# Ordering of the Q/K head-norm pipeline across PE, ACT and DVE, with the `qk_norm` semaphore seeded at start

A Trainium2 kernel in raw Bass, reviewed for correctness before it was run.

## The reference

~~~python
import jax, jax.numpy as jnp
from jax import lax
import numpy as np
D_MODEL = 1024
BATCH = 1
SEQ = 512
DEPTH = 2
DEC_BATCH = 1
DEC_SEQ = 32
PAST_LEN = 256
CHUNK = 64
A_PAST_CHUNKS = 8
N_HEADS_A = 8
HEAD_DIM_A = 64
REL_MIN = -(CHUNK - 1)
REL_MAX = 2 * CHUNK
N_REL = REL_MAX - REL_MIN + 1
N_HEADS_B = 4
HEAD_K_B = 64
HEAD_V_B = 128
GATE_RANK = 16
GATE_NORM = 16.0
CONV_W = 31
D_FF = 4 * D_MODEL
N_AB_LAYERS = (DEPTH + 1) // 2
N_C_LAYERS = DEPTH // 2
EPS = 1e-6
WA = N_HEADS_A * HEAD_DIM_A
KB = N_HEADS_B * HEAD_K_B
VB = N_HEADS_B * HEAD_V_B
P_AB = 3 * WA + 2 * KB + 2 * VB + GATE_RANK
kernel_name = "chunk_band_gla_conformer_hybrid_step"
def rms_norm(x, g):
    xf = x.astype(jnp.float32)
    y = xf * lax.rsqrt(jnp.mean(xf * xf, axis=-1, keepdims=True) + EPS)
    return (y * g.astype(jnp.float32)).astype(x.dtype)
def layer_norm(x, g, b):
    xf = x.astype(jnp.float32)
    mu = jnp.mean(xf, axis=-1, keepdims=True)
    var = jnp.mean(jnp.square(xf - mu), axis=-1, keepdims=True)
    y = (xf - mu) * lax.rsqrt(var + EPS)
    return (y * g.astype(jnp.float32) + b.astype(jnp.float32)).astype(x.dtype)
def ab_project(xn, w_in, q_g, k_g, gate_w, gate_b):
    B, T, _ = xn.shape
    h = xn @ w_in
    o = np.cumsum([0, WA, WA, WA, KB, KB, VB, VB, GATE_RANK])
    qa, ka, va, qb, kb, vb, gb, lr = [h[..., o[n]:o[n + 1]] for n in range(8)]
    qa = rms_norm(qa.reshape(B, T, N_HEADS_A, HEAD_DIM_A), q_g)
    ka = rms_norm(ka.reshape(B, T, N_HEADS_A, HEAD_DIM_A), k_g)
    va = va.reshape(B, T, N_HEADS_A, HEAD_DIM_A)
    qb = qb.reshape(B, T, N_HEADS_B, HEAD_K_B) * (HEAD_K_B ** -0.5)
    kb = kb.reshape(B, T, N_HEADS_B, HEAD_K_B)
    vb = vb.reshape(B, T, N_HEADS_B, HEAD_V_B)
    gb = gb.reshape(B, T, N_HEADS_B, HEAD_V_B)
    logit = (lr @ gate_w + gate_b).astype(jnp.float32)
    la = (jax.nn.log_sigmoid(logit) / GATE_NORM).reshape(B, T, N_HEADS_B, HEAD_K_B)
    return qa, ka, va, qb, kb, vb, gb, la
def rel_bias(table, dist):
    idx = jnp.clip(dist, REL_MIN, REL_MAX) - REL_MIN
    return table[:, idx]
def attend(q, k, v, bias, valid=None):
    s = jnp.einsum('bqhd,bkhd->bhqk', q, k).astype(jnp.float32) * (HEAD_DIM_A ** -0.5)
    s = s + bias.astype(jnp.float32)[None]
    if valid is not None:
        s = jnp.where(valid, s, -1e30)
    p = jax.nn.softmax(s, axis=-1).astype(v.dtype)
    return jnp.einsum('bhqk,bkhd->bqhd', p, v)
def band_attn_prompt(q, k, v, table):
    B, S, H, dh = q.shape
    nc = S // CHUNK
    pad = A_PAST_CHUNKS * CHUNK
    band = pad + CHUNK
    kp = jnp.pad(k, ((0, 0), (pad, 0), (0, 0), (0, 0)))
    vp = jnp.pad(v, ((0, 0), (pad, 0), (0, 0), (0, 0)))
    qc = q.reshape(B, nc, CHUNK, H, dh).swapaxes(0, 1)
    r = jnp.arange(band)
    i = jnp.arange(CHUNK)
    bias = rel_bias(table, (pad + i)[:, None] - r[None, :])
    def one_chunk(args):
        c, qb = args
        kb = lax.dynamic_slice_in_dim(kp, c * CHUNK, band, axis=1)
        vb = lax.dynamic_slice_in_dim(vp, c * CHUNK, band, axis=1)
        valid = (c * CHUNK - pad + r) >= 0
        return attend(qb, kb, vb, bias, valid[None, None, None, :])
    out = lax.map(one_chunk, (jnp.arange(nc), qc))
    return out.swapaxes(0, 1).reshape(B, S, H, dh)
def band_attn_sample(q, k_new, v_new, ck, cv, table):
    T = q.shape[1]
    Lc = ck.shape[1]
    kk = jnp.concatenate([ck.astype(k_new.dtype), k_new], axis=1)
    vv = jnp.concatenate([cv.astype(v_new.dtype), v_new], axis=1)
    qpos = PAST_LEN + jnp.arange(T)
    kpos = jnp.concatenate([PAST_LEN - Lc + jnp.arange(Lc), PAST_LEN + jnp.arange(T)])
    bias = rel_bias(table, qpos[:, None] - kpos[None, :])
    return attend(q, kk, vv, bias)
def gla_chunk(S, inp):
    q, k, v, la = inp
    q = q.astype(jnp.float32)
    k = k.astype(jnp.float32)
    v = v.astype(jnp.float32)
    T = q.shape[1]
    b = jnp.cumsum(la, axis=1)
    causal = jnp.tril(jnp.ones((T, T), dtype=bool))
    diff = b[:, :, None] - b[:, None, :]
    decay = jnp.exp(jnp.where(causal[None, :, :, None, None], diff, -jnp.inf))
    attn = jnp.einsum('bihd,bjhd,bijhd->bhij', q, k, decay)
    o = jnp.einsum('bhij,bjhv->bihv', attn, v) + jnp.einsum('bihd,bhdv->bihv', q * jnp.exp(b), S)
    b_last = b[:, -1]
    S_new = jnp.exp(b_last)[..., None] * S + jnp.einsum(
        'bjhd,bjhv->bhdv', k * jnp.exp(b_last[:, None] - b), v)
    return S_new, o
def gla_prompt(q, k, v, la):
    B, S, H, dk = q.shape
    nc = S // CHUNK
    def to_chunks(a):
        return a.reshape(B, nc, CHUNK, H, a.shape[-1]).swapaxes(0, 1)
    S0 = jnp.zeros((B, H, dk, HEAD_V_B), jnp.float32)
    S_fin, o = lax.scan(gla_chunk, S0, (to_chunks(q), to_chunks(k), to_chunks(v), to_chunks(la)))
    return o.swapaxes(0, 1).reshape(B, S, H, HEAD_V_B), S_fin
def ab_merge(oa, ob, gb, onorm_g, w_out):
    B, T = oa.shape[:2]
    ob = rms_norm(ob.astype(gb.dtype), onorm_g) * jax.nn.silu(gb)
    cat = jnp.concatenate([oa.reshape(B, T, WA), ob.reshape(B, T, VB).astype(oa.dtype)], axis=-1)
    return cat @ w_out
def conv_module(xn, buf, w1, b1, w_dw, b_dw, ln_g, ln_b, w2, b2):
    u = xn @ w1 + b1
    u = u[..., :D_MODEL] * jax.nn.sigmoid(u[..., D_MODEL:])
    full = jnp.concatenate([buf.astype(u.dtype), u], axis=1)
    y = lax.conv_general_dilated(full, w_dw.astype(full.dtype)[:, None, :], window_strides=(1,),
                                 padding='VALID', dimension_numbers=('NWC', 'WIO', 'NWC'),
                                 feature_group_count=D_MODEL) + b_dw
    y = jax.nn.silu(layer_norm(y, ln_g, ln_b))
    return y @ w2 + b2, full[:, -(CONV_W - 1):]
def ffn(xn, w_up, w_down):
    return jnp.square(jax.nn.relu(xn @ w_up)) @ w_down
def setup_inputs(seed: int = 0) -> dict:
    key = jax.random.key(seed)
    ks = jax.random.split(key, 32)
    def nrm(k, shape, scale):
        return jax.random.normal(k, shape, jnp.float32) * scale
    la_len = min(A_PAST_CHUNKS * CHUNK, PAST_LEN)
    return {
        "x_prompt": nrm(ks[0], (BATCH, SEQ, D_MODEL), 1.0),
        "x_sample": nrm(ks[1], (DEC_BATCH, DEC_SEQ, D_MODEL), 1.0),
        "cache_a_k": nrm(ks[2], (N_AB_LAYERS, DEC_BATCH, la_len, N_HEADS_A, HEAD_DIM_A), 1.0),
        "cache_a_v": nrm(ks[3], (N_AB_LAYERS, DEC_BATCH, la_len, N_HEADS_A, HEAD_DIM_A), 1.0),
        "state_b": nrm(ks[4], (N_AB_LAYERS, DEC_BATCH, N_HEADS_B, HEAD_K_B, HEAD_V_B), 0.5),
        "cache_c": nrm(ks[5], (N_C_LAYERS, DEC_BATCH, CONV_W - 1, D_MODEL), 0.5),
        "norm_mix_g": 1.0 + nrm(ks[6], (DEPTH, D_MODEL), 0.02),
        "norm_ffn_g": 1.0 + nrm(ks[7], (DEPTH, D_MODEL), 0.02),
        "w_in_ab": nrm(ks[8], (N_AB_LAYERS, D_MODEL, P_AB), D_MODEL ** -0.5),
        "a_q_norm_g": 1.0 + nrm(ks[9], (N_AB_LAYERS, HEAD_DIM_A), 0.02),
        "a_k_norm_g": 1.0 + nrm(ks[10], (N_AB_LAYERS, HEAD_DIM_A), 0.02),
        "a_rel_bias": nrm(ks[11], (N_AB_LAYERS, N_HEADS_A, N_REL), 0.5),
        "b_gate_w_up": nrm(ks[12], (N_AB_LAYERS, GATE_RANK, KB), GATE_RANK ** -0.5),
        "b_gate_b": nrm(ks[13], (N_AB_LAYERS, KB), 0.1),
        "b_out_norm_g": 1.0 + nrm(ks[14], (N_AB_LAYERS, HEAD_V_B), 0.02),
        "w_out_ab": nrm(ks[15], (N_AB_LAYERS, D_MODEL, D_MODEL), D_MODEL ** -0.5),
        "c_w_pw1": nrm(ks[16], (N_C_LAYERS, D_MODEL, 2 * D_MODEL), D_MODEL ** -0.5),
        "c_b_pw1": nrm(ks[17], (N_C_LAYERS, 2 * D_MODEL), 0.02),
        "c_w_dw": nrm(ks[18], (N_C_LAYERS, CONV_W, D_MODEL), CONV_W ** -0.5),
        "c_b_dw": nrm(ks[19], (N_C_LAYERS, D_MODEL), 0.02),
        "c_ln_g": 1.0 + nrm(ks[20], (N_C_LAYERS, D_MODEL), 0.02),
        "c_ln_b": nrm(ks[21], (N_C_LAYERS, D_MODEL), 0.02),
        "c_w_pw2": nrm(ks[22], (N_C_LAYERS, D_MODEL, D_MODEL), D_MODEL ** -0.5),
        "c_b_pw2": nrm(ks[23], (N_C_LAYERS, D_MODEL), 0.02),
        "w_ffn_up": nrm(ks[24], (DEPTH, D_MODEL, D_FF), D_MODEL ** -0.5),
        "w_ffn_down": nrm(ks[25], (DEPTH, D_FF, D_MODEL), D_FF ** -0.5),
    }
def reference(x_prompt, x_sample, cache_a_k, cache_a_v, state_b, cache_c,
              norm_mix_g, norm_ffn_g, w_in_ab, a_q_norm_g, a_k_norm_g, a_rel_bias,
              b_gate_w_up, b_gate_b, b_out_norm_g, w_out_ab,
              c_w_pw1, c_b_pw1, c_w_dw, c_b_dw, c_ln_g, c_ln_b, c_w_pw2, c_b_pw2,
              w_ffn_up, w_ffn_down):
    xp, xs = x_prompt, x_sample
    akp, avp, aks, avs, sbp, sbs, ccp, ccs = [], [], [], [], [], [], [], []
    for l in range(DEPTH):
        hp = rms_norm(xp, norm_mix_g[l])
        hs = rms_norm(xs, norm_mix_g[l])
        if l % 2 == 0:
            i = l // 2
            proj = (w_in_ab[i], a_q_norm_g[i], a_k_norm_g[i], b_gate_w_up[i], b_gate_b[i])
            qa, ka, va, qb, kb, vb, gb, la = ab_project(hp, *proj)
            oa = band_attn_prompt(qa, ka, va, a_rel_bias[i])
            ob, sb = gla_prompt(qb, kb, vb, la)
            mp = ab_merge(oa, ob, gb, b_out_norm_g[i], w_out_ab[i])
            lp = min(A_PAST_CHUNKS * CHUNK, xp.shape[1])
            akp.append(ka[:, -lp:])
            avp.append(va[:, -lp:])
            sbp.append(sb)
            qa, ka, va, qb, kb, vb, gb, la = ab_project(hs, *proj)
            oa = band_attn_sample(qa, ka, va, cache_a_k[i], cache_a_v[i], a_rel_bias[i])
            sb, ob = gla_chunk(state_b[i].astype(jnp.float32), (qb, kb, vb, la))
            ms = ab_merge(oa, ob, gb, b_out_norm_g[i], w_out_ab[i])
            aks.append(ka)
            avs.append(va)
            sbs.append(sb)
        else:
            j = l // 2
            cp = (c_w_pw1[j], c_b_pw1[j], c_w_dw[j], c_b_dw[j], c_ln_g[j], c_ln_b[j],
                  c_w_pw2[j], c_b_pw2[j])
            zero_buf = jnp.zeros((xp.shape[0], CONV_W - 1, D_MODEL), hp.dtype)
            mp, bp = conv_module(hp, zero_buf, *cp)
            ms, bs = conv_module(hs, cache_c[j], *cp)
            ccp.append(bp)
            ccs.append(bs)
        xp = xp + mp.astype(xp.dtype)
        xs = xs + ms.astype(xs.dtype)
        xp = xp + ffn(rms_norm(xp, norm_ffn_g[l]), w_ffn_up[l], w_ffn_down[l]).astype(xp.dtype)
        xs = xs + ffn(rms_norm(xs, norm_ffn_g[l]), w_ffn_up[l], w_ffn_down[l]).astype(xs.dtype)
    return (xp, xs,
            jnp.stack(akp), jnp.stack(avp), jnp.stack(aks), jnp.stack(avs),
            jnp.stack(sbp), jnp.stack(sbs), jnp.stack(ccp), jnp.stack(ccs))
_drawn_inputs = setup_inputs
def setup_inputs(seed=0):
    import zlib
    import numpy as np
    out = dict(_drawn_inputs(seed))
    spreads = {}
    factors = {'a_q_norm_g': 111.813,
     'b_out_norm_g': 16.531,
     'c_b_dw': 3.75,
     'c_ln_g': 141.157,
     'c_ln_b': 126.556,
     'c_b_pw2': 96.759,
     'norm_ffn_g': 5.043,
     'a_rel_bias': 4.889}
    for name, (base, spread) in spreads.items():
        noise = np.random.default_rng([zlib.crc32(name.encode()), seed]).standard_normal(out[name].shape)
        drawn = base * np.exp(spread * noise) if base else spread * noise
        out[name] = __import__('jax').numpy.asarray(drawn.astype(out[name].dtype))
    for name, factor in factors.items():
        out[name] = (out[name] * factor).astype(out[name].dtype)
    return out
~~~

## The kernel before

This version passed the check below.

Parts that the change does not touch are left out, as marked.

~~~python
from contextlib import ExitStack
import concourse.bass as bass
from concourse import mybir
F32 = mybir.dt.float32
F32R = mybir.dt.float32r
ACT = mybir.ActivationFunctionType
ALU = mybir.AluOpType
AX = mybir.AxisListType
P = 128
D = 1024
KT = D // P
SEQ, DEC = 512, 32
TOK = SEQ + DEC
HALF = TOK // 2
TT = SEQ // P
NF = 4 * D // D
CHUNK = 64
HA, DA = 8, 64
HB, DKB, DVB = 4, 64, 128
PAST = 256
NREL = 192
RANK = 16
CONV = 31
PAD = CONV - 1
CW = SEQ + PAD + DEC
FW = PAD + CW
EPS = 1e-6
NEG = -1e30
# ... lines 29 to 32 left out
U_END = U_FFN1 + 8 * NF
FFN_ORDER = [("up", 0)] + [s for c in range(1, NF) for s in (("up", c), ("down", c - 1))] + [("down", NF - 1)]
X_MIX0, X_CAT, X_FFN0, X_MIX1, X_PW2, X_FFN1 = (8 * n for n in range(6))
V_MIX, V_FFN, V_B1, V_BDW, V_LNG, V_LNB, V_B2, V_GB, V_ON, V_QG, V_KG = 0, 16, 32, 48, 56, 64, 72, 80, 82, 83, 84
V_N = 85
T_Q, T_K, T_V, T_QB, T_KB, T_VB, T_GB = 0, 4, 8, 12, 14, 16, 20
N_PROJ = 24
# ... lines 40 to 43 left out
def hybrid_kernel(nc, x_prompt, x_sample, cache_a_k, cache_a_v, state_b, cache_c, norm_mix_g, norm_ffn_g,
# ... lines 45 to 49 left out
    def sb(stack, name, shape, dt=F32):
        return stack.enter_context(nc.sbuf_tensor(name, shape, dt))
    def sem(name):
        return ctx.enter_context(nc.semaphore(name))
# ... lines 54 to 131 left out
    ps = ctx.enter_context(nc.psum_tensor("ps", [P, 8, 512], F32))
    rel_dram = nc.dram_tensor("rel_scratch", (HA, P, 640), F32, kind="Internal").ap()
# ... lines 134 to 159 left out
    wlr_hi, wlr_lo = sem("wlr_hi"), sem("wlr_lo")
    qk_sq_a, qk_sq_v, qk_ms, qk_std, qk_norm = (sem(n) for n in ("qk_sq_a", "qk_sq_v", "qk_ms", "qk_std", "qk_norm"))
    rel_built, rel_stored, bias_landed, bias_ready = (sem(n) for n in (
        "rel_built", "rel_stored", "bias_landed", "bias_ready"))
# ... lines 164 to 189 left out
    def rows_group(g):
        if g < 15:
            c, kind = g // 3, g % 3
            M = width(c)
# ... lines 194 to 205 left out
    def _(sp):
# ... lines 207 to 221 left out
        def ffn(layer, u0):
            for n, (way, c) in enumerate(FFN_ORDER):
                src = (columns(w_ffn_up[layer], c * D) if way == "up"
                       else columns(w_ffn_down[layer][c * D:(c + 1) * D, :]))
                stream(u0 + 4 * n, 4, src)
        stream(U_IN, 12, columns(w_in_ab[0]), first=True)
        stream(U_OUT, 4, columns(w_out_ab[0]))
        ffn(0, U_FFN0)
        stream(U_PW1, 8, columns(c_w_pw1[0]))
        stream(U_PW2, 4, columns(c_w_pw2[0]))
        ffn(1, U_FFN1)
        yp = y_prompt[0].rearrange("(c p) d -> p c d", p=P)
        for k in range(KT):
            sp.wait_ge(y_stage, 2 * (k + 1))
            sp.dma_start(yp[:, :, k * P:(k + 1) * P], y_rows[:, k % 2, 0:TT, :]).then_inc(y_stored[k % 2], 16)
            sp.dma_start(y_sample[0][:, k * P:(k + 1) * P], y_rows[0:DEC, k % 2, TT, :])\
                .then_inc(y_stored[k % 2], 16)
        for n in range(2):
            sp.wait_ge(y_stored[n], 32 * (KT // 2))
    @block.gpsimd
    def _(pool):
        steps = [0]
        def own(ins):
            ins.then_inc(p_step, 1)
            steps[0] += 1
            pool.wait_ge(p_step, steps[0])
        pool.memset(ones[:], 1.0)
        pool.memset(mean_d[:], 1.0 / D)
        pool.memset(mean_hb[:], 1.0 / DVB)
        pool.memset(eps[:], EPS)
        pool.memset(wlr_h[:].bitcast(F32), 0.0)
        pool.memset(wlr_l[:].bitcast(F32), 0.0)
        pool.memset(mean_ha[:], 0.0)
        own(pool.memset(ident[:], 0.0))
        own(pool.affine_select(out=ident[:], in_=ident[:], compare_op=ALU.not_equal, fill=1.0, base=0,
                               pattern=[[-1, P]], channel_multiplier=1))
        own(pool.memset(mean_ha[0:DA, 0:DA], 1.0 / DA))
        pool.memset(mean_ha[DA:P, DA:P], 1.0 / DA).then_inc(consts, 1)
        pool.wait_ge(consts, 1)
        own(pool.memset(masks[:], 0.0))
        for n, s in enumerate(levels()):
            second = masks[:, n, :].rearrange("p (a h c) -> p a h c", h=2, c=s)[:, :, 1, :]
            na = P // (2 * s)
            own(pool.memset(second, DKB ** -0.5))
            own(pool.affine_select(out=second, in_=second, compare_op=ALU.is_ge, fill=0.0, base=0,
                                   pattern=[[-2 * s, na], [0, s]], channel_multiplier=1))
            own(pool.affine_select(out=second, in_=second, compare_op=ALU.is_ge, fill=0.0, base=s - 1,
                                   pattern=[[2 * s, na], [0, s]], channel_multiplier=-1))
        pool.affine_select(out=masks[:, 7, :], in_=masks[:, 7, :], compare_op=ALU.not_equal, fill=DKB ** -0.5,
                           base=0, pattern=[[-1, P]], channel_multiplier=1).then_inc(consts, 1)
        pool.wait_ge(rel_built, 3)
        pool.dma_start(rel_dram, rel_u[:].to_broadcast((HA, P, 640))).then_inc(rel_stored, 16)
        pool.wait_ge(rel_stored, 16)
        def sum_squares(n, k, parity, first):
            pool.wait_ge(sq_ready, k + (8 * n + 1))
            if first:
                pool.tensor_copy(sumsq[:], sq[:, parity, 0:TOK]).then_inc(sumsq_step, 1)
            else:
                pool.wait_ge(sumsq_step, k + 8 * n)
                pool.tensor_tensor(sumsq[:], sumsq[:], sq[:, parity, 0:TOK], ALU.add).then_inc(sumsq_step, 1)
        def sum_all(n):
            sum_squares(n, 0, 0, True)
            for k in range(1, 4):
                sum_squares(n, k, k % 2, False)
            with pool.Fori(1, KT // 4) as i:
                for q in range(4):
                    sum_squares(n, i * 4 + q, q % 2, False)
        for k in range(KT):
            sum_squares(0, k, k % 2, k == 0)
        pool.wait_ge(qk_norm, 8)
        pool.wait_ge(lr_done, 1)
        pool.dma_start(ck_rows[:], cache_a_k[0, 0].rearrange("(a p) h d -> p a (h d)", p=P)).then_inc(late_landed, 16)
        pool.dma_start(cv_rows[:], cache_a_v[0, 0].rearrange("(a p) h d -> p a (h d)", p=P)).then_inc(late_landed, 16)
        def load_bias(h):
            src = bass.AP(tensor=rel_dram.tensor, offset=h * P * 640 + P - 1, ap=[[640 - 1, P], [1, 512]])
            pool.dma_start(bias[:, h % 2, :], src).then_inc(bias_landed, 16)
            pool.wait_ge(bias_landed, 16 * (h + 1))
            pool.memset(bias[0:CHUNK, h % 2, 512 - CHUNK:512], NEG).then_inc(bias_ready, 1)
        load_bias(0)
        load_bias(1)
        pool.wait_ge(rows_out[0], 8)
        pool.wait_ge(rows_out[1], 7)
        for rows, prompt, sample in ((k_rows, ak_prompt, ak_sample), (v_rows, av_prompt, av_sample)):
            pool.dma_start(prompt[0, 0].rearrange("(c p) h d -> p c (h d)", p=P), rows[:, 0:TT, :])\
                .then_inc(stored, 16)
            pool.dma_start(sample[0, 0].rearrange("t h d -> t (h d)"), rows[0:DEC, TT, :]).then_inc(stored, 16)
        for h in range(2, HA):
            pool.wait_ge(score_read, 5 * (h - 1))
            load_bias(h)
        pool.wait_ge(state_ready, 20)
        pool.dma_start(sb_prompt[0, 0].rearrange("(a b) k v -> (b k) a v", b=2), state[:]).then_inc(stored, 16)
        pool.dma_start(sb_sample[0, 0].rearrange("(a b) k v -> (b k) a v", b=2), state_s[:]).then_inc(stored, 16)
        sum_all(1)
        sum_all(2)
        pool.wait_ge(gemm_done, tile0(U_PW1))
        pool.memset(glu[:, :, 0:PAD], 0.0).then_inc(glu_edges, 1)
        pool.tensor_copy(glu[:, :, PAD + SEQ:PAD + SEQ + PAD], cc_T[:]).then_inc(glu_edges, 1)
        pool.wait_ge(slot_free[0], tile0(U_PW2) // 2)
        pool.wait_ge(slot_free[1], tile0(U_PW2) // 2)
        pool.dma_start(cc_prompt[0, 0], ccn[:, 0, :]).then_inc(stored, 16)
        pool.dma_start(cc_sample[0, 0], ccn[:, 1, :]).then_inc(stored, 16)
        sum_all(3)
        pool.wait_ge(stored, 16 * 8)
    @block.scalar
    def _(act):
        steps = [0]
        def own(ins):
            ins.then_inc(a_step, 1)
            steps[0] += 1
            act.wait_ge(a_step, steps[0])
        rows = lambda v: v.rearrange("a (r p) -> (a r) p", p=P)
        for at, n, src in ((V_MIX, 16, rows(norm_mix_g)), (V_FFN, 16, rows(norm_ffn_g)), (V_B1, 16, rows(c_b_pw1)),
                           (V_BDW, 8, rows(c_b_dw)), (V_LNG, 8, rows(c_ln_g)), (V_LNB, 8, rows(c_ln_b)),
                           (V_B2, 8, rows(c_b_pw2)), (V_GB, 2, rows(b_gate_b)), (V_ON, 1, b_out_norm_g)):
            act.dma_start(vec_rows[at:at + n, :], src).then_inc(rows_landed, 16)
        for at, src in ((V_QG, a_q_norm_g), (V_KG, a_k_norm_g)):
            for b in range(2):
                act.dma_start(vec_rows[at:at + 1, b * DA:(b + 1) * DA], src).then_inc(rows_landed, 16)
        act.dma_start(wlr[:], w_view(w_in_ab[0])[:, :, N_PROJ * P:N_PROJ * P + RANK]).then_inc(rows_landed, 16)
        act.dma_start(dw_rows[:], c_w_dw[0]).then_inc(rows_landed, 16)
        act.dma_start(cc_rows[:], cache_c[0, 0]).then_inc(rows_landed, 16)
        act.dma_start(gate_w[:], b_gate_w_up[0]).then_inc(rows_landed, 16)
        act.dma_start(rel[:], a_rel_bias[0]).then_inc(rows_landed, 16)
        act.dma_start(state_s[:], state_b[0, 0].rearrange("(a b) k v -> (b k) a v", b=2)).then_inc(rows_landed, 16)
        def split_hi(u, i, d):
            s = d % 2
            act.wait_ge(w_landed[s], i * 16 + 16 * (u // 2 + d // 2 + 1))
            if not (u == 0 and isinstance(i, int) and i == 0 and d < 2):
                act.wait_ge(gemm_done, i * 2 * 2 + (tile0(u + d - 2) + 2))
            act.activation(w_h[:, s], w_raw[:, s], ACT.Copy).then_inc(w_hi, 1)
        def phase(u0, units, evacuate, last=False):
            with act.Fori(0, units // 2) as i:
                for s in range(2):
                    split_hi(u0, i, s + 1)
                    evacuate(i, s)
        def square(n, k, parity, ready, at):
            act.wait_ge(ready, at)
            if not (n == 0 and isinstance(k, int) and k < 2):
                act.wait_ge(sumsq_step, k + (8 * n - 1))
            act.activation(sq[:, parity, 0:TOK], resid_tile(k), ACT.Square).then_inc(sq_ready, 1)
        def resid_tile(k):
            return resid[:, k, :] if isinstance(k, int) else \
                resid[:, bass.ds(k, 1), :].rearrange("p o t -> p (o t)")
        act.wait_ge(rows_landed, 16 * 19)
        act.wait_ge(consts, 1)
        act.activation(wlr_h[:, :, 0:RANK], wlr[:], ACT.Copy).then_inc(wlr_hi, 1)
        for k in range(KT):
            square(0, k, k % 2, slot_free[k % 2], k // 2 + 1)
        split_hi(0, 0, 0)
        def norm(n, x0):
            act.wait_ge(ms_ready, n + 1)
            act.activation(halves(sumsq[:]), sum_ps(0), ACT.Sqrt, bias=eps[:, 0:1]).then_inc(std_ready, 1)
            for k in range(KT):
                act.wait_ge(xn_ready, 8 * n + k + 1)
                act.activation(x_h[:, k, :], xn[:, k % 3, :], ACT.Copy).then_inc(xh_ready, 1)
        norm(0, X_MIX0)
        def proj_tile(t):
            return proj[:, bass.ds(t, 1), :].rearrange("p o (a t) -> p (o a) t", a=2)
        def evac_qk(i, s):
            act.wait_ge(gemm_done, i * 4 + (tile0(s) + 1))
            act.activation(proj_tile(i * 4 + 2 * s), slot(0), ACT.Copy)
            act.activation(qk_sq[:, bass.ds(i * 4 + 2 * s, 1), :].rearrange("p o (a t) -> p (o a) t", a=2),
                           slot(0), ACT.Square).then_inc(slot_free[0], 1)
        def evac_rest(i, s):
            act.wait_ge(gemm_done, i * 4 + (tile0(4 + s) + 1))
            act.activation(proj_tile(i * 4 + (8 + 2 * s)), slot(0), ACT.Copy).then_inc(slot_free[0], 1)
            act.wait_ge(qk_ms, i * 2 + (s + 1))
            if s == 0:
                pass
            act.wait_ge(qk_norm, i * 2 + s)
            act.activation(halves(sumsq[:]), sum_ps(s), ACT.Sqrt, bias=eps[:, 0:1]).then_inc(qk_std, 1)
        phase(0, 4, evac_qk)
        phase(4, 8, evac_rest)
        act.wait_ge(lr_done, 1)
        act.activation(halves(lr[:]), ps[0:RANK, 4:6, 0:HALF], ACT.Copy).then_inc(lr_ready, 1)
        act.wait_ge(slot_free[1], tile0(U_OUT) // 2)
        act.activation(proj[:, T_GB:T_GB + 4, :], proj[:, T_GB:T_GB + 4, :], ACT.Silu).then_inc(silu_done, 1)
        for g in range(0, 17, 2):
            act.wait_ge(rows_T, g + 1)
            dst, src = rows_group(g)
            act.activation(dst, src, ACT.Copy).then_inc(rows_out[0], 1)
        for n in range(2):
            act.wait_ge(gate_done, n + 1)
            if n:
                act.wait_ge(gate_ln, 2)
            own(act.activation(halves(gl_a[:]), sum_ps(n), ACT.Abs, bias=vecs[:, V_GB + n:V_GB + n + 1]))
            act.activation(gl_a[:], gl_a[:], ACT.Exp, scale=-1.0).then_inc(gate_abs, 1)
            act.wait_ge(gate_abs, n + 1)
            act.activation(gl_a[:], gl_a[:], ACT.Ln, bias=1.0).then_inc(gate_ln, 1)
            act.wait_ge(gate_ln, 2 * n + 2)
        for n in range(2):
            act.wait_ge(bt_ready, 5 * (n + 1))
            act.activation(eb[:, n, :], bt[:, n, :], ACT.Exp, scale=1.0 / 16).then_inc(eb_ready, 1)
        def exp_scores(n):
            M, nk = width(n % 5), keys(n)
            act.wait_ge(nmax_ready, n + 1)
            act.activation(prob[0:M, n % 3, 0:nk], prob[0:M, n % 3, 0:nk], ACT.Exp, bias=small[0:M, 4 + n % 3:5 + n % 3],
                           accum_out=small[0:M, 8 + n % 3:9 + n % 3]).then_inc(exp_done, 1)
        def copy_probT(n):
            M, nk = width(n % 5), keys(n)
            act.wait_ge(probT_done, n + 1)
            if n >= 2:
                act.wait_ge(o_done, n - 1)
            full = nk // P * M
            ins = act.activation(prob_T[:, n % 2, 0:full], ps[:, 2 + n % 2, 0:full], ACT.Copy)
            if nk % P:
                ins = act.activation(prob_T[0:nk % P, n % 2, full:full + M], ps[0:nk % P, 2 + n % 2, full:full + M],
                                     ACT.Copy)
            ins.then_inc(probT_ready, 1)
        def copy_o(n):
            h, c = n // 5, n % 5
            b = h % 2 * DA
            act.wait_ge(o_done, n + 1)
            act.activation(proj[b:b + DA, T_Q + h // 2, frames(c)], ps[b:b + DA, 4 + n % 2, 0:width(c)],
                           ACT.Copy).then_inc(o_copied, 1)
        for n in range(5 * HA + 2):
            if n < 5 * HA:
                exp_scores(n)
            if 1 <= n <= 5 * HA:
                copy_probT(n - 1)
            if n >= 2:
                copy_o(n - 2)
        for n in range(2):
            act.wait_ge(kd_diff, n + 1)
            act.activation(kd[:, n, :], kd[:, n, :], ACT.Exp, scale=1.0 / 16).then_inc(kd_exp, 1)
        for n in range(2):
            act.wait_ge(kd_T, n + 1)
            src = kd_bank(n)
            act.activation(kd_rows[:, 0:TT, n * P:(n + 1) * P], ps[:, src, :].rearrange("p (c f) -> p c f", f=P),
                           ACT.Copy)
# ... lines 452 to 551 left out
                        act.activation(y_rows[0:DEC, k % 2, TT, :], b[0:DEC, 512:512 + P], ACT.Copy)\
                            .then_inc(y_stage, 1)
        ffn(1, U_FFN1, y_out)
    @block.tensor
    def _(pe):
        pe.wait_ge(rows_landed, 16 * 19)
        pe.wait_ge(consts, 1)
        pe.transpose(ps[:, 4, 0:V_N], vec_rows[:], ident[0:V_N, 0:V_N]).then_inc(vec_T, 1)
        for k in range(KT):
            ins = pe.transpose(ps[:, 5, k * CONV:(k + 1) * CONV], dw_rows[:, k * P:(k + 1) * P], ident[0:CONV, 0:CONV])
        ins.then_inc(vec_T, 1)
        for k in range(KT):
            ins = pe.transpose(ps[:, 6, k * PAD:(k + 1) * PAD], cc_rows[:, k * P:(k + 1) * P], ident[0:PAD, 0:PAD])
        ins.then_inc(vec_T, 1)
        for k in range(KT):
            if k >= 2:
                pe.wait_ge(slot_free[k % 2], k // 2)
            for c in range(TT + 1):
                if k == 0:
                    pe.wait_ge(x_landed[c], 16)
                M = width(c)
                ins = pe.transpose(flat(k % 2)[:, c * P:c * P + M], x_rows[0:M, c, k * P:(k + 1) * P],
                                   ident[0:M, 0:M])
            ins.then_inc(gemm_done, 1)
        def mean_of(dst, src, w, n=HALF, start=True, stop=True):
            for a in range(2):
                ins = pe.matmul(dst[:, a, :], w[:], src[:, a * n:(a + 1) * n], start=start, stop=stop)
            return ins
        def norm(n):
            pe.wait_ge(sumsq_step, 8 * (n + 1))
            mean_of(sum_ps(0), sumsq, mean_d).then_inc(ms_ready, 1)
        def tile(s, m, xh, xl, ready=None):
            for k in range(KT):
                if ready:
                    ready(k)
                w = slice(m * P, (m + 1) * P)
                for q, (a, b) in enumerate(((w_h, xh), (w_h, xl), (w_l, xh))):
                    for t in range(2):
                        ins = pe.matmul(ps[:, 2 * m + t, 0:HALF], a[:, s, k, w], b[:, k, t * HALF:(t + 1) * HALF],
                                        start=(k == 0 and q == 0), stop=(k == KT - 1 and q == 2))
            ins.then_inc(gemm_done, 1)
        def unit(u0, i, s, xh, xl, ready=None):
            pe.wait_ge(w_lo, i * 2 + (u0 + s + 1))
            for m in range(2):
                pe.wait_ge(slot_free[m], i * 2 + tile0(u0 + s) // 2)
                tile(s, m, xh, xl, ready if s == 0 and m == 0 else None)
        def project(u0, units, xh, xl, x0=None, before=lambda i, s: None, after=lambda i, s: None):
            ready = None if x0 is None else (lambda k: pe.wait_ge(xl_ready, x0 + k + 1))
            with pe.Fori(0, units // 2) as i:
                for s in range(2):
                    before(i, s)
                    unit(u0, i, s, xh, xl, ready)
                    after(i, s)
        norm(0)
        project(0, 4, x_h, x_l, X_MIX0)
        def qk_mean(i, s):
            if s == 0:
                pe.wait_ge(slot_free[0], tile0(4) // 2)
            else:
                pe.wait_ge(qk_sq_v, 4)
            if True:
                pe.wait_ge(qk_std, i * 2)
            src = qk_sq[:, bass.ds(i * 2 + s, 1), :].rearrange("p o t -> p (o t)")
            mean_of(sum_ps(s), src, mean_ha).then_inc(qk_ms, 1)
        project(4, 8, x_h, x_l, before=qk_mean)
        pe.wait_ge(wlr_lo, 1)
        pe.wait_ge(qk_std, 8)
        for k in range(KT):
            for q, (a, b) in enumerate(((wlr_h, x_h), (wlr_h, x_l), (wlr_l, x_h))):
                for t in range(2):
                    ins = pe.matmul(ps[:, 4 + t, 0:HALF], a[:, k, :], b[:, k, t * HALF:(t + 1) * HALF],
                                    start=(k == 0 and q == 0), stop=(k == KT - 1 and q == 2))
        ins.then_inc(lr_done, 1)
        pe.wait_ge(slot_free[0], tile0(U_OUT) // 2)
        pe.wait_ge(slot_free[1], tile0(U_OUT) // 2)
        pe.wait_ge(qk_norm, 8)
        for g in range(17):
            if g >= 4:
                pe.wait_ge(rows_out[g % 2], (g - 4) // 2 + 1)
            if g == 15:
                pe.wait_ge(late_landed, 32)
            for n in range(4):
                if g < 15:
                    c = g // 3
                    src = proj[:, (T_K, T_V, T_VB)[g % 3] + n, frames(c)]
                    ins = pe.transpose(ps[0:width(c), g % 4, n * P:(n + 1) * P], src, ident[:])
                else:
                    f = 2 * (g - 15) + n // 2
                    ins = pe.transpose(ps[:, g % 4, n * P:(n + 1) * P], ck_rows[:, n % 2, f * P:(f + 1) * P], ident[:])
            ins.then_inc(rows_T, 1)
        pe.wait_ge(lr_ready, 1)
        for n in range(2):
            mean_of(sum_ps(n), lr, gate_w[:, n * P:(n + 1) * P]).then_inc(gate_done, 1)
        def scores(n):
            h, c = n // 5, n % 5
            b, M = h % 2 * DA, width(c)
            if n >= 2:
                pe.wait_ge(score_read, n - 1)
            q = proj[b:b + DA, T_Q + h // 2, frames(c)]
            k = proj[b:b + DA, T_K + h // 2, :]
            if c < TT:
                ins = pe.matmul(ps[0:M, n % 2, 0:keys(n)], q, k[:, 0:keys(n)], start=True, stop=True)
            else:
                pe.matmul(ps[0:M, n % 2, 0:PAST], q, ck_T[b:b + DA, h // 2, :], start=True, stop=True)
                ins = pe.matmul(ps[0:M, n % 2, PAST:PAST + DEC], q, k[:, SEQ:TOK], start=True, stop=True)
            ins.then_inc(score_done, 1)
        def key_tiles(n):
            return [(j, min(P, keys(n) - j * P)) for j in range((keys(n) + P - 1) // P)]
        def turn(n):
            M = width(n % 5)
            pe.wait_ge(prob_ready, n + 1)
            if n >= 2:
                pe.wait_ge(probT_ready, n - 1)
            for j, w in key_tiles(n):
                ins = pe.transpose(ps[0:w, 2 + n % 2, j * M:(j + 1) * M], prob[0:M, n % 3, j * P:j * P + w],
                                   ident[0:M, 0:M])
            ins.then_inc(probT_done, 1)
        def values(n):
            h, c = n // 5, n % 5
            b, M = h % 2 * DA, width(c)
            pe.wait_ge(probT_ready, n + 1)
            if n >= 2:
                pe.wait_ge(o_copied, n - 1)
            tiles = key_tiles(n)
            for j, w in tiles:
                rows = v_rows[0:w, j, :] if c < TT else (cv_rows[:, j, :] if j < 2 else v_rows[0:w, TT, :])
                ins = pe.matmul(ps[b:b + DA, 4 + n % 2, 0:M], rows[:, h * DA:(h + 1) * DA],
                                prob_T[0:w, n % 2, j * M:(j + 1) * M], start=(j == 0), stop=(j == len(tiles) - 1))
            ins.then_inc(o_done, 1)
        pe.wait_ge(rows_out[0], 9)
        pe.wait_ge(rows_out[1], 8)
        pe.wait_ge(gate_min, 2)
        scores(0)
        scores(1)
        for n in range(5 * HA + 1):
            if n < 5 * HA:
# ... lines 688 to 693 left out
        for n in range(2):
            pe.wait_ge(kd_ready, n + 1)
            for c in range(TT + 1):
                M = width(c)
# ... lines 698 to 702 left out
        def pairs(m):
            h, c, b = head_of(m)
            M = width(c)
# ... lines 706 to 709 left out
            for n in range(0 if c < TT else 2, 8):
                l = lev[b:b + DKB, n, frames(c)] if n < 7 else proj[b:b + DKB, T_KB + h // 2, frames(c)]
                r = l if n < 7 else proj[b:b + DKB, T_QB + h // 2, frames(c)]
                at = 2 * (m % 2) + n // 4
                ins = pe.matmul(ps[0:M, at, n % 4 * P:n % 4 * P + M], l, r, start=True, stop=True)
            ins.then_inc(pairs_done, 1)
        def outputs(m):
            h, c, b = head_of(m)
            M = width(c)
            if m >= 2:
                pe.wait_ge(state_ready, m - 1)
            pe.matmul(ps[b:b + DKB, 6 + m % 2, 0:DVB], kd_rows[0:M, c, h * DKB:(h + 1) * DKB],
                      vb_rows[0:M, c, h * DVB:(h + 1) * DVB], start=True, stop=True).then_inc(kv_done, 1)
            pe.wait_ge(pair_ready, m + 1)
            if m >= 2:
                pe.wait_ge(ob_ready, m - 1)
            o = ps[:, 4 + m % 2, 0:M]
            ins = pe.matmul(o, vb_rows[0:M, c, h * DVB:(h + 1) * DVB], pair[0:M, m % 2, 0:M], start=True, stop=(c == 0))
            if c:
                st = state if c < TT else state_s
                ins = pe.matmul(o, st[b:b + DKB, h // 2, :], qe[b:b + DKB, h // 2, frames(c)], start=False, stop=True)
            ins.then_inc(ob_done, 1)
        pe.wait_ge(kd_rows_ready, 2)
# ... lines 733 to 745 left out
        project(U_OUT, 4, x_h, x_l, X_CAT)
        norm(1)
        def ffn(layer, u0, x0, last):
            for n, (way, c) in enumerate(FFN_ORDER):
                u = u0 + 4 * n
                if way == "up":
                    project(u, 4, x_h, x_l, x0 if c == 0 else None)
                    continue
                pe.wait_ge(hidl_done, 2 + 32 * layer + 8 * (c + 1))
                if c < NF - 1:
                    project(u, 4, hid_h[c % 2], hid_l[c % 2])
                else:
                    last(u, hid_h[c % 2], hid_l[c % 2])
        ffn(0, U_FFN0, X_FFN0, lambda u, h, l: project(u, 4, h, l))
        norm(2)
        project(U_PW1, 8, x_h, x_l, X_MIX1)
        for n in range(2):
            pe.wait_ge(slot_free[n], tile0(U_PW2) // 2 - 1)
        for n in range(2):
            at = SEQ if n == 0 else SEQ + PAD + DEC
            for k in range(KT):
                ins = pe.transpose(flat(n)[0:PAD, k * P:(k + 1) * P], glu[:, k, at:at + PAD], ident[:])
            ins.then_inc(gemm_done, 1)
        for k in range(KT):
            pe.wait_ge(conv_ready, k + 1)
            ins = mean_of(sum_ps(0, CW // 2), cv[:, k, :], mean_d, CW // 2, k == 0, k == KT - 1)
        ins.then_inc(cvmean, 1)
        for k in range(KT):
            pe.wait_ge(cv_sq, k + 1)
            mean_of(sum_ps(1, CW // 2), sq[:, k % 2, :], mean_d, CW // 2, k == 0, k == KT - 1).then_inc(cv_var, 1)
        project(U_PW2, 4, x_h, x_l, X_PW2)
        norm(3)
        def last_down(u, h, l):
            def rows_of(k):
                pe.wait_ge(y_ready, k + 1)
                if k >= 2:
                    pe.wait_ge(y_stage, 2 * (k - 1))
                for c in range(TT + 1):
                    ins = pe.transpose(sum_flat(k % 2)[0:width(c), c * P:(c + 1) * P], y_fin[:, k % 2, frames(c)],
                                       ident[:])
                ins.then_inc(y_T, 1)
            for i in range(2):
                for s in range(2):
                    pe.wait_ge(w_lo, u + 2 * i + s + 1)
                    for m in range(2):
                        k = 4 * i + 2 * s + m
                        pe.wait_ge(slot_free[m], tile0(u + 2 * i + s) // 2)
                        tile(s, m, h, l)
                        if k >= 1:
                            rows_of(k - 1)
            rows_of(KT - 1)
        ffn(1, U_FFN1, X_FFN1, last_down)
    @block.vector
    def _(dve):
        steps = [0]
        def own(ins):
            ins.then_inc(v_step, 1)
            steps[0] += 1
            dve.wait_ge(v_step, steps[0])
        dve.engine_nop().then_inc(hidl_done, 2)
        dve.wait_ge(rows_landed, 16 * 19)
        near = 384 + NREL - 1
        dve.tensor_copy(rel_u[:, 0, 0:383], rel[:, NREL - 1:NREL].to_broadcast((HA, 383))).then_inc(rel_built, 1)
        dve.tensor_copy(rel_u[:, 0, 383:near], rel[:, ::-1]).then_inc(rel_built, 1)
        dve.tensor_copy(rel_u[:, 0, near:640], rel[:, 0:1].to_broadcast((HA, 640 - near))).then_inc(rel_built, 1)
        dve.wait_ge(vec_T, 1)
        own(dve.tensor_copy(vecs[:], ps[:, 4, 0:V_N]))
        for k in range(4):
            dve.tensor_scalar(g_qk[:, k:k + 1], vecs[:, V_QG:V_QG + 1], DA ** -0.5, None, ALU.mult)
            dve.tensor_copy(g_qk[:, 4 + k:5 + k], vecs[:, V_KG:V_KG + 1])
        dve.wait_ge(vec_T, 2)
        dve.tensor_copy(w_dw[:].rearrange("p k c -> p (k c)"), ps[:, 5, 0:KT * CONV])
        dve.wait_ge(vec_T, 3)
        dve.tensor_copy(cc_T[:].rearrange("p k c -> p (k c)"), ps[:, 6, 0:KT * PAD]).then_inc(vec_ready, 1)
        dve.wait_ge(wlr_hi, 1)
        dve.tensor_tensor(wlr_l[:, :, 0:RANK], wlr[:], wlr_h[:, :, 0:RANK].bitcast(F32), ALU.subtract)\
            .then_inc(wlr_lo, 1)
        for k in range(KT):
            dve.wait_ge(gemm_done, k + 1)
            dve.tensor_copy(resid[:, k, :], flat(k % 2)[:, 0:TOK]).then_inc(slot_free[k % 2], 1)
        def split_lo(u, i, d):
            s = d % 2
            dve.wait_ge(w_hi, i * 2 + (u + d + 1))
            dve.tensor_tensor(w_l[:, s], w_raw[:, s], w_h[:, s].bitcast(F32), ALU.subtract).then_inc(w_lo, 1)
        def phase(u0, units, evacuate):
            with dve.Fori(0, units // 2) as i:
                for s in range(2):
                    split_lo(u0, i, s + 1)
                    evacuate(i, s)
        def lo(k, x0, src):
            dve.wait_ge(xh_ready, x0 + k + 1)
            dve.tensor_tensor(x_l[:, k, :], src, x_h[:, k, :].bitcast(F32), ALU.subtract).then_inc(xl_ready, 1)
        def norm(n, x0, gain):
            dve.wait_ge(std_ready, n + 1)
            dve.reciprocal(rstd[:, 0:TOK], sumsq[:]).then_inc(rstd_ready, 1)
            dve.wait_ge(rstd_ready, n + 1 + (8 if n else 0))
            for k in range(KT + 1):
                if k < KT:
                    if k >= 3:
                        dve.wait_ge(xl_ready, x0 + k - 2)
                    dve.scalar_tensor_tensor(out=xn[:, k % 3, :], in0=resid[:, k, :],
                                             scalar=vecs[:, gain + k:gain + k + 1], in1=rstd[:, 0:TOK],
                                             op0=ALU.mult, op1=ALU.mult).then_inc(xn_ready, 1)
                if k >= 1:
                    lo(k - 1, x0, xn[:, (k - 1) % 3, :])
        split_lo(0, 0, 0)
        norm(0, X_MIX0, V_MIX)
        def at(tensor, t):
            return tensor[:, bass.ds(t, 1), :].rearrange("p o t -> p (o t)")
        def evac_qk(i, s):
            dve.wait_ge(gemm_done, i * 4 + (tile0(s) + 2))
            t = i * 4 + (2 * s + 1)
            dve.tensor_copy(halves(at(proj, t)), slot(1)).then_inc(slot_free[1], 1)
            dve.wait_ge(slot_free[1], i * 2 + (tile0(s) // 2 + 1))
            dve.tensor_tensor(at(qk_sq, t), at(proj, t), at(proj, t), ALU.mult).then_inc(qk_sq_v, 1)
        def evac_rest(i, s):
            dve.wait_ge(gemm_done, i * 4 + (tile0(4 + s) + 2))
            dve.tensor_copy(halves(at(proj, i * 4 + (8 + 2 * s + 1))), slot(1)).then_inc(slot_free[1], 1)
            t = i * 2 + s
            dve.wait_ge(qk_std, t + 1)
            dve.reciprocal(rstd[:, 0:TOK], sumsq[:]).then_inc(rstd_ready, 1)
            dve.wait_ge(rstd_ready, t + 2)
            dve.scalar_tensor_tensor(out=at(proj, t), in0=at(proj, t), scalar=g_qk[:, bass.ds(t, 1)],
                                     in1=rstd[:, 0:TOK], op0=ALU.mult, op1=ALU.mult).then_inc(qk_norm, 1)
        phase(0, 4, evac_qk)
        phase(4, 8, evac_rest)
# ... lines 872 to 876 left out
        for n in range(2):
# ... lines 878 to 885 left out
            dve.wait_ge(bt_ready, 5 * (n + 1))
            dve.engine_nop().then_inc(gate_min, 1)
        def biased(n):
            h, c = n // 5, n % 5
# ... lines 890 to 936 left out
        def mask_pairs(m):
# ... lines 938 to 942 left out
            if m >= 2:
                dve.wait_ge(ob_done, m - 1)
            dve.engine_nop().then_inc(masked_done, 1)
            dve.tensor_reduce(pair[0:M, m % 2, 0:M], masked[0:M, m % 2, l0:8, 0:M].rearrange("p l i -> p i l"), AX.X,
                              ALU.add).then_inc(pair_ready, 1)
# ... lines 948 to 1069 left out
        def y_out(u):
            for i in range(2):
                for s in range(2):
                    if u + 2 * i + s + 1 < U_END:
                        split_lo(u, i, s + 1)
                    for m in range(2):
# ... lines 1076 to 1081 left out
                        dve.wait_ge(y_ready, k + 1)
                        dve.engine_nop().then_inc(slot_free[m], 1)
        ffn(1, U_FFN1, y_out)
    ctx.close()
_INS = ["x_prompt", "x_sample", "cache_a_k", "cache_a_v", "state_b", "cache_c", "norm_mix_g", "norm_ffn_g",
# ... lines 1087 to 1089 left out
_OUTS = [("y_prompt", (1, 512, 1024)), ("y_sample", (1, 32, 1024)),
# ... lines 1091 to 1094 left out
def kernel(**inputs):
# ... lines 1096 to 1100 left out
    for name in _INS:
# ... lines 1102 to 1106 left out
        args[name] = nc.dram_tensor(f"in_{name}", a.shape, mybir.dt.from_np(a.dtype), kind="ExternalInput").ap()
    for name, shape in _OUTS:
        args[name] = nc.dram_tensor(f"out_{name}", shape, F32, kind="ExternalOutput").ap()
# ... lines 1110 to 1113 left out
~~~

## The change

The second projection phase interleaves weight units with the per-head RMS norm of the Q and K tiles: PE averages the squares into one of two PSUM pairs, ACT takes the square root into `sumsq`, and DVE inverts it and scales the tile. The change seeds `qk_norm` with 2 at the start of the DVE stream, so that both rotating buffers count as free. PE then paces its writes of `sum_ps(s)` on `qk_norm` instead of on `qk_std`. Every other wait on `qk_norm` moves up by two.

~~~diff
--- before.py
+++ after.py
@@ -287,9 +287,9 @@
                 for q in range(4):
                     sum_squares(n, i * 4 + q, q % 2, False)
         for k in range(KT):
             sum_squares(0, k, k % 2, k == 0)
-        pool.wait_ge(qk_norm, 8)
+        pool.wait_ge(qk_norm, 10)
         pool.wait_ge(lr_done, 1)
         pool.dma_start(ck_rows[:], cache_a_k[0, 0].rearrange("(a p) h d -> p a (h d)", p=P)).then_inc(late_landed, 16)
         pool.dma_start(cv_rows[:], cache_a_v[0, 0].rearrange("(a p) h d -> p a (h d)", p=P)).then_inc(late_landed, 16)
         def load_bias(h):
@@ -385,11 +385,9 @@
         def evac_rest(i, s):
             act.wait_ge(gemm_done, i * 4 + (tile0(4 + s) + 1))
             act.activation(proj_tile(i * 4 + (8 + 2 * s)), slot(0), ACT.Copy).then_inc(slot_free[0], 1)
             act.wait_ge(qk_ms, i * 2 + (s + 1))
-            if s == 0:
-                pass
-            act.wait_ge(qk_norm, i * 2 + s)
+            act.wait_ge(qk_norm, i * 2 + (s + 2))
             act.activation(halves(sumsq[:]), sum_ps(s), ACT.Sqrt, bias=eps[:, 0:1]).then_inc(qk_std, 1)
         phase(0, 4, evac_qk)
         phase(4, 8, evac_rest)
         act.wait_ge(lr_done, 1)
@@ -608,10 +606,9 @@
             if s == 0:
                 pe.wait_ge(slot_free[0], tile0(4) // 2)
             else:
                 pe.wait_ge(qk_sq_v, 4)
-            if True:
-                pe.wait_ge(qk_std, i * 2)
+            pe.wait_ge(qk_norm, i * 2 + (s + 1))
             src = qk_sq[:, bass.ds(i * 2 + s, 1), :].rearrange("p o t -> p (o t)")
             mean_of(sum_ps(s), src, mean_ha).then_inc(qk_ms, 1)
         project(4, 8, x_h, x_l, before=qk_mean)
         pe.wait_ge(wlr_lo, 1)
@@ -623,9 +620,9 @@
                                     start=(k == 0 and q == 0), stop=(k == KT - 1 and q == 2))
         ins.then_inc(lr_done, 1)
         pe.wait_ge(slot_free[0], tile0(U_OUT) // 2)
         pe.wait_ge(slot_free[1], tile0(U_OUT) // 2)
-        pe.wait_ge(qk_norm, 8)
+        pe.wait_ge(qk_norm, 10)
         for g in range(17):
             if g >= 4:
                 pe.wait_ge(rows_out[g % 2], (g - 4) // 2 + 1)
             if g == 15:
@@ -802,8 +799,9 @@
             ins.then_inc(v_step, 1)
             steps[0] += 1
             dve.wait_ge(v_step, steps[0])
         dve.engine_nop().then_inc(hidl_done, 2)
+        dve.engine_nop().then_inc(qk_norm, 2)
         dve.wait_ge(rows_landed, 16 * 19)
         near = 384 + NREL - 1
         dve.tensor_copy(rel_u[:, 0, 0:383], rel[:, NREL - 1:NREL].to_broadcast((HA, 383))).then_inc(rel_built, 1)
         dve.tensor_copy(rel_u[:, 0, 383:near], rel[:, ::-1]).then_inc(rel_built, 1)
~~~

## The check

The check is the build for the chip, then a run in the instruction-level simulator with its race detector on. The run must end, and the outputs must be finite and agree with the reference within bounds. The ways it can end:

A. it passes
B. a data race: two accesses to the same memory (SBUF, PSUM or DRAM) that nothing orders, a PSUM bank conflict among them
C. a semaphore race: a wait that different increments can meet, or an increment or clear that is not ordered with a wait and can change what the wait sees
D. deadlock or hang: instructions wait on each other for ever, whether the build finds the cycle, the simulator stops, or the run times out
E. NaN or inf turns up in an output or on the way
F. wrong values: finite, but they differ from the reference by more than the check allows
G. a read of memory that was never written or still holds another tile's data, or an access out of bounds
H. the build refuses the kernel: no space, an operand or instruction that the hardware rules do not allow, or a check of the builder such as low-precision accumulation
I. the chip stops the program with an error

## The review, before the run

Write t = 2i + s for the eight Q/K tiles. `project(4, 8, ...)` makes four trips of two, so t runs from 0 to 7.

**Increment count.** `qk_norm` gets 2 from `dve.engine_nop().then_inc(qk_norm, 2)` and 1 from each `scalar_tensor_tensor` in `evac_rest`, so it ends at 10. The two final waits, on Pool and on PE before the row transposes, now ask for 10, which still means all eight norms. Among the lines shown, the only other waits on `qk_norm` are the two inside the loops.

**ACT writes `sumsq`.** The old wait was `i * 2 + s` without a seed. The new one is `i * 2 + (s + 2)` with a seed of 2. Both demand t finished norms, so DVE's reciprocal of tile t-1 has read `sumsq` before ACT overwrites it. At t = 0 the seed meets the wait. The earlier readers of `sumsq`, from `norm(0)`, are ordered as before through `xn_ready` and the first phase.

**PE writes `sum_ps(s)`.** This is the place that deserves the least trust, because the direct ACT-to-PE wait on `qk_std` is gone.
- The last reader of the same pair is ACT's Sqrt of tile t-2.
- The new wait is `qk_norm >= t + 1`, so t-1 real norms, so norm t-2 is complete.
- DVE passes `dve.wait_ge(qk_std, t + 1)` before each norm, so norm t-2 implies that Sqrt t-2 has completed.
- t = 2 needs 3 (the seed plus norm 0). t = 3 needs 4 (norms 0 and 1). t = 7 needs 8 (norms 0 to 5, and tile 5 is the last user of `sum_ps(1)`).
- t = 0 and t = 1 pass on the seed and have no predecessor in this loop. The kept waits on `slot_free[0]` and `qk_sq_v` cover the squares.

At s = 0 the old wait also required Sqrt t-1. That Sqrt reads the other pair, and nothing PE writes at t touches it. The unit's own PSUM slots are guarded by `slot_free`. The low-rank matmul into banks 4 and 5 still waits for `qk_std` 8.

**Deadlock.** PE at t waits for norm t-2. That norm needs `gemm_done` of unit 4+t-2 and `qk_ms` t-1, both issued by PE earlier. It also needs DVE's `split_lo` for unit 4+t-1, which needs ACT's `split_hi`, which waits for unit 4+t-3. All lie behind PE's position. PE's unit 4+t already needed `slot_free[1]` from DVE's evacuation t-1, which follows norm t-2 in DVE's stream, so the new wait adds no new kind of dependency. The seed sits ahead of every DVE wait, so it cannot be held up.

**Semaphore race.** Only DVE increments `qk_norm`, in program order, and nothing clears it. Norm 0 comes long after the seed, behind waits. The seed jumps from 0 to 2, and PE's first wait, for 1, can be met only by that jump. `hidl_done` is already seeded by an `engine_nop` that adds 2, so the builder and simulator accept this form.

**Row transposes and Pool loads.** K rows read normalised `proj` tiles only after `qk_norm` 10. The `ck_rows` and `cv_rows` loads keep both of their waits.

**Numerics, shapes, initialisation.** No data instruction, operand or layout changes. The sole new instruction is a nop on DVE.

**Left-over doubt.** An elided line might still wait for the unshifted 8. DVE goes straight from `evac_rest` into elided code, but the consumers of normalised Q and K that are shown go through PE, which waits for 10.

Chances: A 94%, B 2%, C 1.5%, D 1%, E 0.2%, F 0.5%, G 0.3%, H 0.4%, I 0.1%.
Forecast: A

## The result

The version passed the check.

## Which parts matter

Each of these was run through the same check:

- the change without its part at lines 291 to 291 (from `pool.wait_ge(qk_norm, 8)`) of the kernel before: passed the check
- the change without its part at lines 389 to 391 (from `if s == 0:`) of the kernel before: failed with a data race ("RaceCondition: Single-core race (core 0) / WRITE(sumsq) without proper synchronization with prior op READ(sumsq) which is DVE instruction #58, but this WRITE is only synchronized with DVE instructions through #56. / Prior Instruction I-8918 : DVE Reciprocal wait:S[qk_std]>=R[DVE_tmp_8915] out=[dt.float32@rstd_set:[[574, 128], [1, 544]]] in=[dt.float32@sumsq_set:[[544, 128], [1, 544]]]  update:S[rstd_ready]++1")
- the change without its part at lines 612 to 613 (from `if True:`) of the kernel before: passed the check

## Why

Number the eight Q/K tiles t = 2i + s, from 0 to 7. After the seed, `qk_norm` is 2 plus the number of finished head norms.

**`sumsq`, ACT after DVE.** This is the one part whose need a run proves. ACT's Sqrt of tile t overwrites the `sumsq` that DVE's reciprocal of tile t-1 read. `act.wait_ge(qk_norm, i * 2 + (s + 2))` asks for t real norms, and norm t-1 follows its reciprocal in DVE's stream. That is the old strength, moved up by the seed.

With the old wait kept beside the seed, the check reported a write of `sumsq` against a `DVE Reciprocal` numbered #58, ordered only through #56. Counting the DVE instructions printed, from 1, with waits left out and loop trips unrolled:
- 17 set-up instructions, 8 `resid` copies and one `split_lo` give 26.
- `norm(0)` takes 27 to 43.
- The first phase takes 4 times 3, so 44 to 55.
- #56 is the `split_lo` of trip t = 0, #57 its copy and #58 its reciprocal.

The colliding write is therefore the Sqrt of t = 1. Its old wait was for 1, which the seed alone meets. PE's `qk_mean` of t = 1 waits for 2, also met by the seed. What remained was PE's wait on `w_lo` for that unit, which reaches back only to #56. The numbering rule is inferred from the fit.

**`sum_ps(s)`, PE after ACT.** The last reader of the pair is the Sqrt of tile t-2. `pe.wait_ge(qk_norm, i * 2 + (s + 1))` asks for t-1 real norms, so norm t-2 is done, and it came after DVE's `dve.wait_ge(qk_std, t + 1)` for that tile.

The old wait `pe.wait_ge(qk_std, i * 2)` also passed when kept. It asks for t square roots at s = 0 and t-1 at s = 1, so Sqrt t-2 is covered either way. The new wait is a valid replacement, not a needed one. Having neither wait was not run.

**Progress.** DVE's `engine_nop` seed precedes all its waits. Without it (not run), PE would stop in `qk_mean` of t = 0, waiting for `qk_norm` 1, ahead of its own increment of `qk_ms`. ACT's Sqrt of t = 0 comes after ACT's wait for that `qk_ms`. DVE's norm 0 comes after its wait for that Sqrt's `qk_std`. That norm would be the first to raise `qk_norm`, so all three would wait in a ring.

**Final waits.** PE's wait for 10 means all eight norms before it transposes `T_K` rows. Left at 8 (not run), it would itself prove six. The other waits would still bring norm 6, through `slot_free[1]`, but by the lines printed norm 7 would stay unordered against the read of its tile.

Pool's wait left at 8 passed. `lr_done` follows PE's `pe.wait_ge(qk_std, 8)`, and the eighth Sqrt needed seven norms, so only norm 7 is left unproved for Pool. What the loaded `ck_rows` and `cv_rows` share memory with is not printed, so why norm 7 does not matter there is not settled.

The runs say nothing about whether the new pacing is faster.

## On a chip

No run on a chip is shown. The simulator pass rests on its race detector seeing every order that matters; the Trainium skill's PSUM page says that two engines meeting in one bank and quadrant are not arbitrated but raise an error and can corrupt data, so the PE and ACT turns on `sum_ps(s)` are among the ones to watch.

## The review in hindsight

The forecast was right. The step that decided it was to subtract the seed from every threshold before judging it: "Both demand t finished norms, so DVE's reciprocal of tile t-1 has read `sumsq` before ACT overwrites it." The run with the old ACT wait confirms that reading, with a race on exactly that buffer.

The runs do not test its ranking of risk. It gave the least trust to PE's write of `sum_ps(s)`, and its argument there holds; the pass with the old PE wait kept shows only that the old wait suffices too. That could have been worked out in the same way: `qk_std` at `i * 2` is t square roots at s = 0 and t-1 at s = 1, which already covers Sqrt t-2.

The ACT wait guards a single buffer, not a pair. Its paragraph gave a general argument, which holds, with only t = 0 worked. Trying t = 1 with the unshifted value would have shown that the seed alone meets it and that nothing else holds back the overwrite.

The left-over doubt, an elided wait still at 8, did not lead to a failure. Pool's own wait left at 8 passes too.

## What to carry to other kernels

When a semaphore is seeded with a starting count, subtract the seed from every wait on it and ask how many real events remain; a wait left at its old number silently allows that many more events to be missing. Try the first trips, where the seed alone can meet the wait: here that is where the unshifted wait raced on a single shared buffer. A neighbouring wait may order the same accesses, so a part that can be left out and still pass is not thereby wrong, nor is it shown to be needed.
